# A change to a kernel

A Trainium2 kernel in raw Bass. Each change is traced through the code before it is run; then its result is given, and at the end why.

## The inputs

From the reference program:

~~~python
D_MODEL = 1024
BATCH = 1
SEQ = 256
DEPTH = 2
MIX_WIDTH = D_MODEL
GMLP_WIDTH = MIX_WIDTH // 2
N_GMLP_HEADS = 8
GMLP_HEAD_DIM = GMLP_WIDTH // N_GMLP_HEADS
CHUNK = 128
DIFF_WIDTH = MIX_WIDTH - GMLP_WIDTH
N_DIFF_HEADS = 4
DIFF_V_DIM = DIFF_WIDTH // N_DIFF_HEADS
DIFF_HEAD_DIM = DIFF_V_DIM // 2
BLOCK_Q = 128
IN_WIDTH = 2 * GMLP_WIDTH + 3 * DIFF_WIDTH
D_FF = ((8 * D_MODEL // 3 + 127) // 128) * 128
N_EXPERTS = 8
TOP_K = 2
D_FF_EXPERT = D_FF
N_DENSE = (DEPTH + 1) // 2
N_MOE = DEPTH // 2
N_MOD = 6
EPS = 1e-6
kernel_name = "hybrid_gmlp_diffattn_moe_adaln"
_drawn_inputs = setup_inputs
def setup_inputs(seed: int = 0) -> dict:
    key = jax.random.key(seed)
    ks = jax.random.split(key, 32)
    f32 = jnp.float32
    nrm = lambda k, shape, s: jax.random.normal(k, shape, f32) * s
    D = D_MODEL
    return {
        "x": nrm(ks[0], (BATCH, SEQ, D), 1.0),
        "c": nrm(ks[1], (BATCH, D), 1.0),
        "w_ada": nrm(ks[2], (DEPTH, D, N_MOD * D), 0.5 * D ** -0.5),
        "b_ada": nrm(ks[3], (DEPTH, N_MOD * D), 0.02),
        "norm1_g": 1.0 + nrm(ks[4], (DEPTH, D), 0.02),
        "norm2_g": 1.0 + nrm(ks[5], (DEPTH, D), 0.02),
        "w_in": nrm(ks[6], (DEPTH, D, IN_WIDTH), D ** -0.5),
        "w_out": nrm(ks[7], (DEPTH, MIX_WIDTH, D), MIX_WIDTH ** -0.5),
        "gmlp_vnorm_g": 1.0 + nrm(ks[8], (DEPTH, GMLP_WIDTH), 0.02),
        "gmlp_ws": nrm(ks[9], (DEPTH, N_GMLP_HEADS, CHUNK, CHUNK), CHUNK ** -0.5),
        "gmlp_bs": 1.0 + nrm(ks[10], (DEPTH, N_GMLP_HEADS, CHUNK), 0.1),
        "lam_q1": nrm(ks[11], (DEPTH, DIFF_HEAD_DIM), 0.1),
        "lam_k1": nrm(ks[12], (DEPTH, DIFF_HEAD_DIM), 0.1),
        "lam_q2": nrm(ks[13], (DEPTH, DIFF_HEAD_DIM), 0.1),
        "lam_k2": nrm(ks[14], (DEPTH, DIFF_HEAD_DIM), 0.1),
        "diff_subln_g": 1.0 + nrm(ks[15], (DEPTH, DIFF_V_DIM), 0.02),
        "ffn_w_gate": nrm(ks[16], (N_DENSE, D, D_FF), D ** -0.5),
        "ffn_w_up": nrm(ks[17], (N_DENSE, D, D_FF), D ** -0.5),
        "ffn_w_down": nrm(ks[18], (N_DENSE, D_FF, D), D_FF ** -0.5),
        "w_router": nrm(ks[19], (N_MOE, D, N_EXPERTS), D ** -0.5),
        "moe_w_gate": nrm(ks[20], (N_MOE, N_EXPERTS, D, D_FF_EXPERT), D ** -0.5),
        "moe_w_up": nrm(ks[21], (N_MOE, N_EXPERTS, D, D_FF_EXPERT), D ** -0.5),
        "moe_w_down": nrm(ks[22], (N_MOE, N_EXPERTS, D_FF_EXPERT, D), D_FF_EXPERT ** -0.5),
        "final_g": 1.0 + nrm(ks[23], (D,), 0.02),
    }
def setup_inputs(seed=0):
    import zlib
    import numpy as np
    out = dict(_drawn_inputs(seed))
    spreads = {}
    factors = {'norm1_g': 7.039,
     'norm2_g': 3.762,
     'gmlp_vnorm_g': 8.0,
     'lam_q1': 4.446,
     'lam_k1': 4.929,
     'lam_q2': 6.103,
     'lam_k2': 5.383,
     'diff_subln_g': 25.076,
     'final_g': 8.525}
    for name, (base, spread) in spreads.items():
        noise = np.random.default_rng([zlib.crc32(name.encode()), seed]).standard_normal(out[name].shape)
        drawn = base * np.exp(spread * noise) if base else spread * noise
        out[name] = __import__('jax').numpy.asarray(drawn.astype(out[name].dtype))
    for name, factor in factors.items():
        out[name] = (out[name] * factor).astype(out[name].dtype)
    return out
~~~

## The kernel

This version passes the check below. Parts that the changes do not touch are left out, as marked.

~~~python
import math
from contextlib import ExitStack
import numpy as np
import concourse.bass as bass
from concourse import mybir
from concourse.alu_op_type import AluOpType as ALU
ACT = mybir.ActivationFunctionType
AX = mybir.AxisListType
F32 = mybir.dt.float32
F32R = mybir.dt.float32r
I32 = mybir.dt.int32
U32 = mybir.dt.uint32
P = 128
D = 1024
KT = D // P
SEQ = 256
NT = SEQ // P
DEPTH = 2
GW = 512
NG = 8
GD = GW // NG
NH = 4
DV = 128
DH = 64
# ... lines 25 to 27 left out
FB = 256
NBLK = FF // FB
CB = 512
EPS = 1e-6
NEG = -1e30
RING = 11
NB = 3
NB_MOE = 6
CHUNK = 2048
# ... lines 37 to 39 left out
SLOTS = 96
# ... lines 41 to 45 left out
BY_HALF = [(0, 0), (1, 0), (0, 1), (1, 1)]
BY_TILE = [(0, 0), (0, 1), (1, 0), (1, 1)]
# ... lines 48 to 71 stand in the diff
                    s += [("gate", 0, b, 0), ("up", 0, b, 0)]
                if BESIDE_FFN[b]:
                    s.append(("ada", *BESIDE_FFN[b], 0))
# ... lines 75 to 87 left out
def trunk(nc, t, out):
    STREAM = chunk_stream()
    WHERE = {c: n for n, c in enumerate(STREAM)}
    ADA = [(c[1], c[2]) for c in STREAM if c[0] == "ada" and c[3] == 0]
    N0 = len(STREAM)
    EXPERT = expert_chunks()
# ... lines 94 to 110 left out
    with ctx:
# ... lines 112 to 121 left out
        raw = sb("raw", [P, RING, CHUNK])
        w_hi = sb("w_hi", [P, NB, SUB], F32R)
        w_lo = sb("w_lo", [P, NB, SUB], F32R)
        mod = sb("mod", [P, 6, D])
# ... lines 126 to 128 left out
        ones_r = sb("ones_r", [P, P], F32R)
        ident_r = sb("ident_r", [P, P], F32R)
        ident = ident_r[:, :].bitcast(F32)
# ... lines 132 to 135 left out
        ada_acc = sb("ada_acc", [P, 2, CB])
# ... lines 137 to 143 left out
        std = sb("std", [P, NT])
        rstd = sb("rstd", [P, NT])
# ... lines 146 to 151 left out
        hT_hi = sb("hT_hi", [P, KT, SEQ], F32R)
# ... lines 153 to 162 left out
        hT = sb("hT", [P, KT, SEQ], offset=base)
# ... lines 164 to 170 left out
        kT = sb("kT", [P, NH, SEQ], offset=at_mod + SC1 * D * 4)
# ... lines 172 to 177 left out
        h_tok = sb("h_tok", [P, NT, D], offset=zbase)
# ... lines 179 to 211 left out
        before = sb("before", [P, P], offset=o + FB * 4)
# ... lines 213 to 247 left out
        bank = [ctx.enter_context(nc.psum_tensor(f"bank{i}", [P, 512], F32)) for i in range(8)]
        def wait_quarter(engine, sems, stage, n):
            engine.wait_ge(sems[n % 2], 2 * stage + n // 2 + 1)
        def is_scale(i):
            return ADA[i][1] // 2 in (SC1, SC2)
# ... lines 253 to 263 stand in the diff
        def tr_bank(i, half, a):
# ... lines 265 to 273 left out
        def sum_bank(i):
# ... lines 275 to 280 stand in the diff
        def sem(name):
            return ctx.enter_context(nc.semaphore(name))
        chunk_in = [sem(f"chunk_in{i}") for i in range(RING)]
# ... lines 284 to 305 left out
        ada_mm = sem("ada_mm")
        ada_out = sem("ada_out")
        std_done = sem("std_done")
        h_scaled = sem("h_scaled")
        h_done = sem("h_done")
        h_own = sem("h_own")
        tr_mm = sem("tr_mm")
        tr_hi = sem("tr_hi")
        tr_lo = sem("tr_lo")
        in0_used = sem("in0_used")
        q_out = sem("q_out")
# ... lines 317 to 320 left out
        u_out = sem("u_out")
# ... lines 322 to 324 left out
        qk_out_a = sem("qk_out_a")
# ... lines 326 to 452 left out
        def _(sp):
# ... lines 454 to 457 left out
            sp.dma_start(gain[:, :], t["norm1_g"][0].partition_broadcast(P)).then_inc(gain0_in, 16)
            for n, c in enumerate(STREAM):
                if n >= RING:
                    ahead = n + 1 if c[0] == "gate" else n
                    if DIRECT[ahead - RING]:
                        sp.wait_ge(in0_used, direct_no(ahead - RING))
                    else:
# ... lines 465 to 471 stand in the diff
                  .then_inc(chunk_in[slot], 16)
                if n == 1:
                    sp.dma_start(x[:, :, :], t["x"][0].rearrange("(a p) d -> p a d", p=P)).then_inc(x_in, 16)
            def load_expert(e, turn):
                for j, (kind, b) in enumerate(EXPERT):
                    n = N0 + j
                    ahead = n + 1 if kind == "gate" else n
                    past = EXPERT[ahead - N0 - RING][0]
# ... lines 480 to 498 left out
        def _(pool):
# ... lines 500 to 511 left out
            pool.tensor_copy(ones_r[:, :], raw_ones[:, :]).then_inc(consts, 1)
# ... lines 513 to 515 left out
            def broadcast(dst, row, signal):
                pool.dma_start(dst, row.partition_broadcast(P)).then_inc(signal, 16)
            gains = [t["norm1_g"][0], t["norm2_g"][0], t["norm1_g"][1], t["norm2_g"][1], t["final_g"]]
# ... lines 519 to 530 stand in the diff
                    .then_inc(mixer_in, 16)
# ... lines 532 to 541 left out
            def v_scaled(layer):
                pool.wait_ge(vrstd_done, layer + 1)
                pool.wait_ge(vgain_in, 16 * (layer + 1))
                for a in range(NT):
                    va = z[:, a, GW:2 * GW]
                    vg = va.rearrange("p (g n) -> p g n", g=NG)
                    pool.tensor_tensor(vg, vg, gstat[:, NG * a:NG * a + NG].unsqueeze(2).to_broadcast([P, NG, GD]),
                                       ALU.mult).then_inc(v_step2, 1)
# ... lines 550 to 560 stand in the diff
            v_scaled(0)
            load_gain(2)
            pool.wait_ge(h_scaled, 5)
# ... lines 564 to 616 left out
        def _(act):
            steps = [0]
            def then(ins):
                steps[0] += 1
                ins.then_inc(act_step, 1)
                act.wait_ge(act_step, steps[0])
# ... lines 623 to 648 left out
            def row_square(i, a, half, junk):
# ... lines 650 to 652 left out
                if half == 0:
                    then(act.activation(mean0[:, a:a + 1], ssq[:, 0, a:a + 1], ACT.Identity,
                                        bias=eps_col[:, 0:1], scale=1.0 / D))
# ... lines 656 to 669 left out
            ada_no = [4]
            ada_seen = [4]
            def modulation_out(before_block=None):
                upto_block = ada_no[0] if before_block is None else before_block
                for i in range(ada_seen[0], upto_block):
                    if not is_scale(i):
                        act.wait_ge(ada_mm, i + 1)
                        act.activation(mod_block(i), sum_bank(i)[:, :], ACT.Copy).then_inc(ada_out, 1)
                ada_seen[0] = max(ada_seen[0], upto_block)
            def bias(i):
                layer, j = ADA[i]
                row = MOD_BLOCKS * layer + j
                if i >= 2:
                    act.wait_ge(bias_used, i - 1)
                act.activation(ada_bias[:, i % 2, :], b_rows[:, :], ACT.Copy, scale=ident[:, row:row + 1])\
                   .then_inc(bias_in, 1)
            def modulation_next():
                i = ada_no[0]
                ada_no[0] += 1
                modulation_out(i)
                if i + 2 < len(ADA):
                    bias(i + 2)
# ... lines 692 to 697 left out
            def transposed(i, half):
                act.wait_ge(tr_mm, 4 * i + 2 * half + 1)
                act.activation(hT[:, 4 * half:4 * half + 4, 0:P],
                               tr_bank(i, half, 0)[:, :].rearrange("p (k n) -> p k n", k=4), ACT.Copy).then_inc(tr_hi, 2)
# ... lines 702 to 721 left out
            for layer in range(DEPTH):
                if layer:
# ... lines 724 to 729 left out
                    row_square(2, 1, 1, h_tok)
                    tile_hi(3, 0, 1)
# ... lines 732 to 751 stand in the diff
                    if h >= 2:
                        act.wait_ge(at_mm, NH * layer + h - 1)
                    for m in range(2):
                        for a in range(NT):
                            cols = slice(0, P) if a == 0 else slice(P, 3 * P)
                            act.activation(prob(h, m, cols), score_bank(h, m)[:, cols], ACT.Exp,
                                           bias=st[:, 4 + 2 * m + a:5 + 2 * m + a], scale=DH ** -0.5,
                                           accum_out=st[:, 8 + 2 * m + a:9 + 2 * m + a]).then_inc(exp_done, 1)
                def head_out(h):
                    act.wait_ge(o_mm, NH * layer + h + 1)
                    for a in range(NT):
                        c0 = 2 * GW + DV * h
                        act.activation(z[:, a, c0:c0 + DV], bank[1][:, DV * a:DV * a + DV], ACT.Copy).then_inc(o_out, 1)
                    for a in range(NT):
                        c0 = 2 * GW + DV * h
# ... lines 767 to 769 left out
                def gates_gelu():
                    for a in range(NT):
                        c0 = CB * IN_ORDER[G_AT]
# ... lines 773 to 779 left out
                def head_roots():
                    act.wait_ge(osq_done, NT * NH * (layer + 1))
                    act.activation(gstat[:, 40:48], gstat[:, 32:40], ACT.Sqrt, bias=eps_col[:, 0:1],
                                   scale=1.0 / DV).then_inc(ostd_done, 1)
                def u_gelu():
                    block_done(U_AT)
# ... lines 786 to 792 stand in the diff
                    wait_chunk("out", n)
# ... lines 794 to 800 stand in the diff
                            modulation_out()
                    if piece == 6:
                        evacuate(Q_AT, q_out)
                    if piece == 8:
# ... lines 805 to 816 stand in the diff
                            act.activation(lam_exp[:, :, :], lam_sum[:, :, :], ACT.Exp).then_inc(lam_exps, 1)
# ... lines 818 to 837 left out
                head_out(3)
# ... lines 839 to 853 stand in the diff
                    row_square(1, 0, 0, h_tok)
                    row_square(1, 0, 1, h_tok)
                    row_square(1, 1, 0, h_tok)
# ... lines 857 to 970 left out
        def _(dve):
            steps = [0]
            def then(ins):
                steps[0] += 1
                ins.then_inc(dve_step, 1)
                dve.wait_ge(dve_step, steps[0])
# ... lines 977 to 984 left out
            ada_no = [0]
            ada_seen = [0]
            def modulation_out(upto_block=None):
                upto_block = ada_no[0] if upto_block is None else upto_block
                for i in range(ada_seen[0], upto_block):
                    layer, j = ADA[i]
                    src = sum_bank(i)
                    if is_scale(i):
                        dve.wait_ge(ada_mm, i + 1)
                        norm_no = 2 * layer + (j // 2 == SC2)
                        if norm_no == 0:
                            dve.wait_ge(gain0_in, 16)
                        else:
                            dve.wait_ge(gain_in, 16 * norm_no)
                        half = j % 2
                        dve.scalar_tensor_tensor(out=mod_block(i), in0=src[:, :], scalar=1.0,
                                                 in1=gain[:, CB * half:CB * half + CB], op0=ALU.add,
                                                 op1=ALU.mult).then_inc(ada_out, 1)
                        dve.wait_ge(ada_out, i + 1)
                        dve.sem_inc(gain_used, 1)
                    elif i < 4:
                        dve.wait_ge(ada_mm, i + 1)
                        dve.tensor_copy(mod_block(i), src[:, :]).then_inc(ada_out, 1)
                ada_seen[0] = max(ada_seen[0], upto_block)
            def ada_half(half, tiles=range(4)):
# ... lines 1010 to 1016 stand in the diff
                    dve.wait_ge(bias_in, i + 1)
                n = WHERE[("ada", layer, j, half)]
                dve.wait_ge(chunk_in[n % RING], landed(n))
                for q in tiles:
                    k = 4 * half + q
                    first = half == 0 and q == start
                    ins = dve.scalar_tensor_tensor(
                        out=acc, in0=raw[:, n % RING, CB * q:CB * q + CB], scalar=silu_c[:, k:k + 1],
                        in1=ada_bias[:, i % 2, :] if first else acc, op0=ALU.mult, op1=ALU.add)
                    if first:
                        ins.then_inc(bias_used, 1)
                        dve.wait_ge(bias_used, i + 1)
                    elif q < 3:
                        then(ins)
                    else:
                        ins.then_inc(split_done, 2)
                        dve.wait_ge(split_done, taken(n, 1))
                if half == 1 and tiles[-1] == 3:
                    ada_no[0] += 1
            def norm(i, a_piece, b_piece, dst, quarters=range(4)):
                order = BY_HALF if a_piece is not None else BY_TILE
                for n in quarters:
                    a, half = order[n]
                    if half == 0:
                        dve.wait_ge(std_done, NT * i + a + 1)
                        then(dve.reciprocal(rstd[:, a:a + 1], std[:, a:a + 1]))
                    cols = slice(CB * half, CB * half + CB)
                    by = gain[:, cols] if a_piece is None else mod[:, a_piece, cols]
                    dve.scalar_tensor_tensor(out=dst[:, a, cols], in0=x[:, a, cols], scalar=rstd[:, a:a + 1],
                                             in1=by, op0=ALU.mult, op1=ALU.mult)\
                       .then_inc(out_ready if a_piece is None else h_scaled, 1)
                    if b_piece is not None and n % 2:
                        dve.wait_ge(h_scaled, 4 * i + n + 1)
                        dve.tensor_tensor(dst[:, a, cols], dst[:, a, cols], mod[:, b_piece, cols], ALU.add).then_inc(h_own, 1)
# ... lines 1051 to 1066 left out
            def row_update(stage, order, n, src, piece):
# ... lines 1068 to 1076 left out
                dve.tensor_tensor(x[:, a, cols], x[:, a, cols], y_scaled[:, n % 2, :], ALU.add).then_inc((x_step, x_own)[a], 1)
            def transposed_lo(hi, lo, i, half):
                for a in range(NT):
                    dve.wait_ge(tr_hi, 4 * i + 2 * half + a + 1)
                    k0 = 4 * (1 - half if i in (1, 4) else half)
                    dve.tensor_tensor(lo[:, k0:k0 + 4, P * a:P * a + P],
                                      tr_bank(i, half, a)[:, :].rearrange("p (k n) -> p k n", k=4),
# ... lines 1084 to 1093 stand in the diff
                dve.tensor_copy(hT[:, 4 * half:4 * half + 4, P:2 * P],
                                tr_bank(i, half, 1)[:, :].rearrange("p (k n) -> p k n", k=4)).then_inc(tr_lo, 2)
            def in_lo(layer, piece):
                j, half, q = IN_ORDER[piece // 4], piece // 2 % 2, piece % 2
                n = WHERE[("in", layer, j, half)]
                split_lo(S_IN[layer] + piece, taken(n, q), raw[:, n % RING, q * SUB:(q + 1) * SUB], flat)
            def gu_lo(b, q):
                n = WHERE[("gate", 0, b, 0)]
# ... lines 1102 to 1131 stand in the diff
                        then(dve.tensor_tensor(lam_rows[:, 2 * i, :, :], lam_rows[:, 2 * i, :, :],
                                               lam_rows[:, 2 * i + 1, :, :], ALU.mult))
                        dve.tensor_reduce(lam_sum[:, i, :], lam_rows[:, 2 * i, :, :], axis=AX.X, op=ALU.add)\
# ... lines 1135 to 1142 left out
                def mixer_rows():
                    for g in range(2):
                        dve.wait_ge(ws_mm, 2 * layer + g + 1)
                        dve.tensor_tensor(wsT[:, 4 * g:4 * g + 4, :],
                                          bank[4 + g][:, :].rearrange("p (g n) -> p g n", g=4),
                                          upto[:, :].unsqueeze(1).to_broadcast([P, 4, P]), ALU.mult).then_inc(ws_out, 1)
                    dve.wait_ge(mixer_in, 48 * (layer + 1))
                    lam_init = 0.8 - 0.6 * math.exp(-0.3 * layer)
                    then(dve.tensor_scalar(subln[:, :], subln[:, :], 1.0 - lam_init, None, ALU.mult))
# ... lines 1152 to 1181 left out
                def head_turned(h):
# ... lines 1183 to 1185 left out
                    if h == 1:
                        dve.wait_ge(sc_mm, NH * (layer + 1))
                    dve.tensor_copy((aT, aT_odd)[h % 2][:, :], bank[7][:, 0:3 * P]).then_inc(at_out, 1)
                def out_lo(piece):
                    j, half = (piece // 2) % 2, 1 - piece // 4
                    n = WHERE[("out", layer, j, half)]
                    q = piece % 2
                    split_lo(S_OUT[layer] + piece, taken(n, q), raw[:, n % RING, q * SUB:(q + 1) * SUB], flat)
# ... lines 1194 to 1200 stand in the diff
                        copy_block(G_AT, g_out)
# ... lines 1202 to 1216 stand in the diff
                    if piece == 12:
# ... lines 1218 to 1240 left out
                dve.reciprocal(gstat[:, 0:16], gstat[:, 16:32]).then_inc(vrstd_done, 1)
                dve.wait_ge(ostd_done, layer + 1)
                dve.wait_ge(o_out, NT * NH * (layer + 1))
                then(dve.reciprocal(gstat[:, 48:56], gstat[:, 40:48]))
                for a in range(NT):
                    for h in range(NH):
                        oh = z[:, a, 2 * GW + DV * h:2 * GW + DV * h + DV]
# ... lines 1248 to 1253 stand in the diff
                for half in range(2):
                    dve.wait_ge(vm_mm, 2 * layer + half + 1)
                    for g in range(4):
                        gg = 4 * half + g
# ... lines 1258 to 1268 stand in the diff
                        dve.wait_ge(split_used, S_OUT[layer] + 6)
                    elif a == 0:
                        dve.wait_ge(out_tile, layer + 1)
                    else:
                        dve.wait_ge(split_used, S_OUT[layer] + 8)
# ... lines 1274 to 1291 stand in the diff
                    gu_lo(0, 1)
                    row_norm(1, 1, 0, 1, SC2, SH2, h_tok)
                    row_norm(1, 2, 1, 0, SC2, SH2, h_tok)
# ... lines 1295 to 1465 left out
            def mix_quarter(n):
                a, half = BY_TILE[n]
                cols = slice(CB * half, CB * half + CB)
                both = y_pairs[a][:, 0, cols]
# ... lines 1470 to 1494 left out
        def _(pe):
            def three(dst, a_hi, a_lo, b_hi, b_lo, first, last):
                pe.matmul(dst, a_hi, b_hi, start=first, stop=False)
                pe.matmul(dst, a_lo, b_hi, start=False, stop=False)
                return pe.matmul(dst, a_hi, b_lo, start=False, stop=last)
            ada_no = [4]
            def ada_first(i, half):
                dst = bank[7 - i % 2][:, :]
                if half == 0 and i >= 2:
# ... lines 1504 to 1516 stand in the diff
                layer, j = ADA[i]
                pe.wait_ge(split_done, taken(WHERE[("ada", layer, j, 1)], 1))
                pe.wait_ge(ada_out, i)
                pe.matmul(sum_bank(i)[:, :], ones_r[:, :].bitcast(F32), ada_acc[:, i % 2, :], start=True, stop=True)\
                  .then_inc(ada_mm, 1)
# ... lines 1522 to 1531 left out
            def h_transposes(i, norm_no, half):
                transposes(i, half, lambda a, k: h_tok[:, a, P * k:P * k + P],
                           lambda a: wait_quarter(pe, (h_done, h_own), norm_no, 2 * half + a))
            def tile_turned(i, a, half):
                wait_rows(pe, (h_done, h_own), i - 1, a, half)
                for k in range(4):
                    last = pe.transpose(tr_bank(i, half, a)[:, P * k:P * k + P],
                                        h_tok[:, a, P * (4 * half + k):P * (4 * half + k) + P], ident[:, :])
                last.then_inc(tr_mm, 1)
            def turned(layer, part):
# ... lines 1542 to 1558 stand in the diff
                    pe.wait_ge(ada_out, ada_no[0])
                    tile_turned(3, 0, 0)
                def scores(h):
                    for a in range(NT):
                        for m in range(2):
                            dst = score_bank(h, m)
# ... lines 1565 to 1593 left out
                def mixer_turned():
                    pe.wait_ge(mixer_in, 48 * (layer + 1))
                    for half in range(2):
                        for g in range(4):
# ... lines 1598 to 1603 stand in the diff
                    if a == 1 and t >= 1:
                        pe.wait_ge(done[t - 1], NT * layer + 1)
                def direct(t, sub, a, kk):
# ... lines 1607 to 1613 stand in the diff
                    pe.wait_ge(split_done, taken(WHERE[("in", layer, IN_ORDER[t], sub // 2)], sub % 2))
# ... lines 1615 to 1621 stand in the diff
                if layer:
                    pe.wait_ge(tr_lo, 4 * 3 + 1)
# ... lines 1624 to 1627 left out
                    pe.wait_ge(tr_lo, 4 * 3 + 3)
# ... lines 1629 to 1650 stand in the diff
                        pe.wait_ge(k_out, NT * (layer + 1))
                        pe.wait_ge(ws_out, 2 * (layer + 1))
                        turned(layer, 1)
                    if piece == 10:
                        pe.wait_ge(qk_out_a, 3 * (layer + 1))
# ... lines 1656 to 1673 left out
                    if piece == 19:
# ... lines 1675 to 1681 stand in the diff
                            n = WHERE[("in", 0, IN_ORDER[t], sub // 2)]
                            pe.wait_ge(chunk_in[n % RING], landed(n))
# ... lines 1684 to 1697 left out
                def mix_tile(a, k):
                    c0 = P * k if k < 4 else 2 * GW + P * (k - 4)
# ... lines 1700 to 1741 left out
                if BESIDE_IN[layer][4]:
                    ada_sum()
# ... lines 1744 to 1751 stand in the diff
                out_piece(7, [1])
# ... lines 1753 to 1940 left out
~~~

## The check

Each version is built for the chip and then run in the instruction-level simulator with its race detector on. The run must end, and the outputs must be finite and agree with the reference within bounds. A version can fail by a data race, a semaphore race, a deadlock, NaN or inf, wrong values, a read of memory that it has not written, or a refusal by the build. The simulator fills memory that was never written with NaN and refuses most reads of bytes that still belong to an earlier tile.

## Change 1, to the kernel above

~~~diff
--- before.py
+++ after.py
@@ -48,24 +48,34 @@
 SH1, SC1, G1, SH2, SC2, G2 = range(6)
 IN_ORDER = [2, 3, 4, 1, 0]
 Q_AT, K_AT, V_AT, G_AT, U_AT = range(5)
-BESIDE_IN = [[(0, 4), (0, 5), (0, 6), (0, 7), (0, 8)], [(1, 9), (1, 10), (1, 11), None, None]]
-BESIDE_OUT = [(0, 9), None]
+BESIDE_IN = [[(0, 4), (0, 5), (0, 6), (0, 7), (0, 8), (0, 9)], [(1, 9), (1, 10), (1, 11), None, None]]
 BESIDE_FFN = [(0, 10), (0, 11), (1, 0), (1, 1), (1, 2), (1, 3), (1, 4), (1, 5), (1, 6), (1, 7), (1, 8), None]
 FIRST_ADA = [2, 0, 3, 1]
+FIRST_TILE = [2, 2, 0, 2]
+START_READS = [(i, half) for i in range(4) if FIRST_TILE[i] for half in range(2)]
+IN_PIECES = [[(0, 0), (0, 1), (1, 0), (1, 1), (0, 2), (0, 3), (1, 2), (1, 3)] + [(t, s) for t in range(2, 5) for s in range(4)],
+             [(t, s) for t in range(5) for s in range(4)]]
+IN0_DONE = [3, 4, 6, 8, 10]
 WARM_HEAD, WARM_NORM, WARM_ROUTER, WARM_WAIT = 8, 16, 4, 8
 def chunk_stream():
-    s = [("ada", 0, j, half) for j in FIRST_ADA for half in range(2)]
+    s = [("ada", 0, j, half) for j in FIRST_ADA[:2] for half in range(2)]
+    for t in range(2):
+        s.append(("in", 0, IN_ORDER[t], 0))
+        s += [("ada", 0, FIRST_ADA[2 + t], half) for half in range(2)]
     for layer in range(DEPTH):
         for t, j in enumerate(IN_ORDER):
             for half in range(2):
+                if (layer, half) == (0, 0) and t < 2:
+                    continue
                 s.append(("in", layer, j, half))
-                if BESIDE_IN[layer][t]:
+                if layer == 0 and t < 3:
+                    s += [("ada", *BESIDE_IN[0][t if t < 2 else 2 + half], both) for both in range(2)]
+                elif layer == 0:
+                    s.append(("ada", *BESIDE_IN[0][t + 1], half))
+                elif BESIDE_IN[layer][t]:
                     s.append(("ada", *BESIDE_IN[layer][t], half))
         s += [("out", layer, 0, 1), ("out", layer, 1, 1)]
-        for j in range(2):
-            if BESIDE_OUT[layer]:
-                s.append(("ada", *BESIDE_OUT[layer], j))
-            s.append(("out", layer, j, 0))
+        s += [("out", layer, 0, 0), ("out", layer, 1, 0)]
         if layer == 0:
             for b in range(NBLK + 1):
                 if b < NBLK:
@@ -253,11 +263,15 @@
         def mod_block(i):
             piece, half = divmod(ADA[i][1], 2)
             return mod[:, piece, CB * half:CB * half + CB]
-        def in_bank(t, a):
+        def in_bank(layer, t, a):
+            if layer == 0 and t == K_AT:
+                return bank[2 + a]
             return bank[(2 * t + a) % 3]
         def score_bank(h, m):
             return bank[3 + 2 * (h % 2) + m]
-        def qk_bank(part, a):
+        def qk_bank(layer, part, a):
+            if layer == 0 and part == 0:
+                return bank[6 + a]
             return bank[(3, 6, 4, 5)[2 * part + a]]
         def out_bank(j, a):
             return bank[(1, 3, 0, 2)[2 * j + a]]
@@ -275,6 +289,8 @@
             layer, j = ADA[i]
             if i < 4:
                 return bank[7 - i % 2]
+            if (layer, j) in BESIDE_IN[0]:
+                return bank[(0, 0, 0, 2, 7, 7)[BESIDE_IN[0].index((layer, j))]]
             if (layer, j) in BESIDE_IN[layer][:3]:
                 return bank[(2 * BESIDE_IN[layer].index((layer, j)) + 1) % 3]
             return bank[7]
@@ -465,7 +481,9 @@
                         sp.wait_ge(split_done, freed(ahead - RING, STREAM[ahead - RING][0]))
                     for past in STREAM[max(n - RING, 0):ahead - RING + 1]:
                         if past[0] == "ada" and (past[1], past[2]) in ADA[:4]:
-                            sp.wait_ge(start_read, 2 * ADA.index((past[1], past[2])) + past[3] + 1)
+                            read = (ADA.index((past[1], past[2])), past[3])
+                            if read in START_READS:
+                                sp.wait_ge(start_read, START_READS.index(read) + 1)
                 slot, _ = slot_count(c[0], n)
                 src = chunk_source(c)
                 sp.dma_start(raw[:, slot, :].rearrange("p (k n) -> p k n", n=src.shape[2]), src)\
@@ -519,12 +537,6 @@
             def load_gain(i):
                 pool.wait_ge(gain_used, 2 * i)
                 broadcast(gain[:, :], gains[i], gain_in)
-            def shift_h(i, dst, piece, quarters=(0, 2)):
-                for n in quarters:
-                    a, half = BY_HALF[n]
-                    pool.wait_ge(h_scaled, 4 * i + n + 1)
-                    cols = slice(CB * half, CB * half + CB)
-                    pool.tensor_tensor(dst[:, a, cols], dst[:, a, cols], mod[:, piece, cols], ALU.add).then_inc(h_done, 1)
             def load_mixer(layer):
                 pool.dma_start(ws_raw[:, :, :], t["gmlp_ws"][layer].rearrange("g a b -> a g b")).then_inc(mixer_in, 16)
                 pool.dma_start(bsT[:, :], t["gmlp_bs"][layer].rearrange("g a -> a g"), allow_slow_non_contiguous=True)\
@@ -550,11 +562,11 @@
                     pool.wait_ge(v_step2, NT * layer + a + 1)
                     pool.tensor_tensor(va, va, vgain[:, :], ALU.mult).then_inc(v_done, 1)
             pool.wait_ge(consts, 6)
+            pool.wait_ge(ada_out, 4)
             for i, name in enumerate(("lam_q1", "lam_k1", "lam_q2", "lam_k2")):
                 broadcast(lam_rows[:, i, :, :], t[name].rearrange("l n -> (l n)"), lam_in)
             load_mixer(0)
             pool.dma_start(w_route[:, :, :], t["w_router"][0].rearrange("(k p) e -> p k e", p=P)).then_inc(route_in, 16)
-            shift_h(0, h_tok, SH1)
             load_gain(1)
             load_vgain(0)
             v_squares(0)
@@ -732,20 +744,21 @@
                     tile_hi(3, 1, 0)
                 else:
                     std_of_rows(0, h_tok)
-                    for i in range(2, 5):
-                        bias(i)
+                    bias(2)
+                    bias(3)
                     transposed(0, 0)
+                    bias(4)
                     bias(5)
                 def block_done(t):
                     if layer == 0:
-                        act.wait_ge(in0_used, 2 * (t + 1))
+                        act.wait_ge(in0_used, IN0_DONE[t])
                     else:
                         act.wait_ge(split_used, S_IN[layer] + 4 * (t + 1))
                 def evacuate(t, signal):
                     block_done(t)
                     c0 = CB * IN_ORDER[t]
                     for a in range(NT):
-                        act.activation(z[:, a, c0:c0 + CB], in_bank(t, a)[:, :], ACT.Copy).then_inc(signal, 1)
+                        act.activation(z[:, a, c0:c0 + CB], in_bank(layer, t, a)[:, :], ACT.Copy).then_inc(signal, 1)
                 def exponentials(h):
                     st = hstat[:, h % 2, :]
                     act.wait_ge(negmax, NH * layer + h + 1)
@@ -786,7 +799,7 @@
                     act.wait_ge(at_mm, NH * (layer + 1))
                     for a in range(NT):
                         c0 = CB * IN_ORDER[U_AT]
-                        act.activation(z[:, a, c0:c0 + CB], in_bank(U_AT, a)[:, :], ACT.Gelu_apprx_tanh).then_inc(u_out, 1)
+                        act.activation(z[:, a, c0:c0 + CB], in_bank(layer, U_AT, a)[:, :], ACT.Gelu_apprx_tanh).then_inc(u_out, 1)
                 def out_hi(piece):
                     j, half = (piece // 2) % 2, 1 - piece // 4
                     n = WHERE[("out", layer, j, half)]
@@ -794,7 +807,9 @@
                     q = piece % 2
                     split_hi(S_OUT[layer] + piece, raw[:, n % RING, q * SUB:(q + 1) * SUB], flat)
                 for piece in range(20):
-                    if piece >= 4 and piece % 4 == 0:
+                    if layer == 0 and piece in (4, 7, 9, 11, 13, 17):
+                        modulation_next()
+                    if layer and piece >= 4 and piece % 4 == 0:
                         if BESIDE_IN[layer][piece // 4 - 1]:
                             modulation_next()
                         else:
@@ -805,12 +820,12 @@
                         for a in range(NT):
                             act.wait_ge(qk_mm, 4 * layer + a + 1)
                             act.activation(qT[:, :, P * a:P * a + P],
-                                           qk_bank(0, a)[:, :].rearrange("p (h n) -> p h n", h=NH), ACT.Copy).then_inc(qk_out_a, 1)
+                                           qk_bank(layer, 0, a)[:, :].rearrange("p (h n) -> p h n", h=NH), ACT.Copy).then_inc(qk_out_a, 1)
                     if piece == 10:
                         evacuate(K_AT, k_out)
                     if piece == 12:
                         act.wait_ge(qk_mm, 4 * layer + NT + 2)
-                        act.activation(kT[:, :, P:2 * P], qk_bank(1, 1)[:, :].rearrange("p (h n) -> p h n", h=NH),
+                        act.activation(kT[:, :, P:2 * P], qk_bank(layer, 1, 1)[:, :].rearrange("p (h n) -> p h n", h=NH),
                                        ACT.Copy).then_inc(qk_out_a, 1)
                         if layer == 0:
                             act.wait_ge(lam_dots, 1)
@@ -839,15 +854,11 @@
                 head_roots()
                 u_gelu()
                 transposed_hi(hT_hi, 3 * layer + 1, 0)
-                if BESIDE_IN[layer][4]:
-                    modulation_next()
                 then(act.activation(scratch[:, :], eps_col[:, :], ACT.Sqrt))
                 for piece in range(2, 8):
                     out_hi(piece)
                     if piece == 3:
                         transposed_hi(hT_hi, 3 * layer + 1, 1)
-                    if piece == 6 and BESIDE_OUT[layer]:
-                        modulation_next()
                 modulation_out()
                 if layer == 0:
                     gu_hi(0, 0)
@@ -1010,7 +1021,7 @@
                 i = ada_no[0]
                 layer, j = ADA[i]
                 acc = ada_acc[:, i % 2, :]
-                start = 2 if i < 4 else 0
+                start = FIRST_TILE[i] if i < 4 else 0
                 if half == 0 and tiles[0] == start:
                     if i >= 2:
                         dve.wait_ge(ada_mm, i - 1)
@@ -1084,10 +1095,7 @@
                                       hi[:, k0:k0 + 4, P * a:P * a + P].bitcast(F32),
                                       ALU.subtract).then_inc(tr_lo, 1)
             def beside(i, piece):
-                if i == 0:
-                    if piece == 2:
-                        transposed(0, 1)
-                elif piece == 2:
+                if i and piece == 2:
                     tile_lo(i, 1, 1)
             def transposed(i, half):
                 dve.wait_ge(tr_mm, 4 * i + 2 * half + 2)
@@ -1102,30 +1110,53 @@
                 split_lo(S_FFN + split_in_block(b, q), taken(n, q), gu_raw(n, q), pairs)
             dve.wait_ge(silu_c_done, 1)
             dve.wait_ge(pool_step, 5)
-            for n in range(4):
-                for half in range(2):
-                    ada_half(half, (2, 3))
-                modulation_out(n)
-                if n == 2:
-                    dve.wait_ge(ada_out, 2)
-                    norm(0, SC1, SH1, h_tok, range(2))
+            def first_scaled(half):
+                cols = slice(CB * half, CB * half + CB)
+                dve.wait_ge(ada_out, 2 * half + 1)
+                for a in range(NT):
+                    if half == 0:
+                        dve.wait_ge(std_done, a + 1)
+                        then(dve.reciprocal(rstd[:, a:a + 1], std[:, a:a + 1]))
+                    dve.scalar_tensor_tensor(out=h_tok[:, a, cols], in0=x[:, a, cols], scalar=rstd[:, a:a + 1],
+                                             in1=mod[:, SC1, cols], op0=ALU.mult, op1=ALU.mult).then_inc(h_scaled, 1)
+            def first_shifted(half):
+                cols = slice(CB * half, CB * half + CB)
+                dve.wait_ge(ada_out, 2 * half + 2)
+                for a in range(NT):
+                    dve.wait_ge(h_scaled, 2 * half + a + 1)
+                    dve.tensor_tensor(h_tok[:, a, cols], h_tok[:, a, cols], mod[:, SH1, cols], ALU.add)\
+                       .then_inc((h_done, h_own)[a], 1)
+            ada_half(0, (2, 3))
+            ada_half(1, (2, 3))
+            modulation_out(1)
+            ada_half(0, (2, 3))
+            ada_half(1, (2, 3))
+            first_scaled(0)
+            modulation_out(2)
+            first_shifted(0)
             transposed(0, 0)
-            modulation_out()
+            ada_half(0, range(4))
+            ada_half(1, range(4))
+            modulation_out(3)
+            first_scaled(1)
+            ada_half(0, (2, 3))
+            ada_half(1, (2, 3))
+            modulation_out(4)
+            first_shifted(1)
+            transposed(0, 1)
             dve.wait_ge(consts, 6)
             for layer in range(DEPTH):
                 dve.wait_ge(ada_out, ada_no[0])
-                if layer == 0:
-                    norm(0, SC1, SH1, h_tok, range(2, 4))
                 def block_done(t):
                     if layer == 0:
-                        dve.wait_ge(in0_used, 2 * (t + 1))
+                        dve.wait_ge(in0_used, IN0_DONE[t])
                     else:
                         dve.wait_ge(split_used, S_IN[layer] + 4 * (t + 1))
                 def copy_block(t, signal):
                     block_done(t)
                     c0 = CB * IN_ORDER[t]
                     for a in range(NT):
-                        dve.tensor_copy(z[:, a, c0:c0 + CB], in_bank(t, a)[:, :]).then_inc(signal, 1)
+                        dve.tensor_copy(z[:, a, c0:c0 + CB], in_bank(layer, t, a)[:, :]).then_inc(signal, 1)
                 def lambda_dots():
                     dve.wait_ge(lam_in, 64)
                     for i in range(2):
@@ -1194,7 +1225,7 @@
                 for piece in range(20):
                     t, half, q = piece // 4, piece // 2 % 2, piece % 2
                     if piece % 4 == 0 and t >= 2:
-                        modulation_out(ada_no[0] - (1 if BESIDE_IN[layer][t - 1] else 0))
+                        modulation_out(ada_no[0] - (1 if layer == 0 or BESIDE_IN[layer][t - 1] else 0))
                     if piece == 14:
                         copy_block(V_AT, v_out)
                     if piece == 18:
@@ -1202,15 +1233,18 @@
                     if layer and piece > 1:
                         in_lo(layer, piece)
                     beside(3 * layer, piece)
-                    if BESIDE_IN[layer][t]:
+                    if piece == (8, 7)[layer]:
+                        mixer_rows()
+                    if layer == 0 and piece < 12:
+                        if piece >= 4:
+                            ada_half(piece % 2, range(4))
+                    elif layer == 0 or BESIDE_IN[layer][t]:
                         ada_half(half, (2 * q, 2 * q + 1))
-                    if piece == 3 and layer == 0:
+                    if piece == 6 and layer == 0:
                         lambda_dots()
-                    if piece == 7:
-                        mixer_rows()
                     if piece == 11:
                         dve.wait_ge(qk_mm, 4 * layer + NT + 1)
-                        dve.tensor_copy(kT[:, :, 0:P], qk_bank(1, 0)[:, :].rearrange("p (h n) -> p h n", h=NH))\
+                        dve.tensor_copy(kT[:, :, 0:P], qk_bank(layer, 1, 0)[:, :].rearrange("p (h n) -> p h n", h=NH))\
                            .then_inc(qk_out_v, 1)
                         if layer == 0:
                             lambdas()
@@ -1248,6 +1282,8 @@
                         dve.scalar_tensor_tensor(out=oh, in0=oh, scalar=gstat[:, 48 + NH * a + h:49 + NH * a + h],
                                                  in1=subln[:, :], op0=ALU.mult, op1=ALU.mult).then_inc(ob_done, 1)
                 transposed_lo(hT_hi, hT_lo, 3 * layer + 1, 0)
+                if layer == 0:
+                    modulation_out(ada_no[0] - 1)
                 out_lo(2)
                 out_lo(3)
                 dve.wait_ge(u_out, NT * (layer + 1))
@@ -1258,11 +1294,7 @@
                         ug = z[:, :, GD * gg:GD * gg + GD]
                         dve.scalar_tensor_tensor(out=ug, in0=bank[6 + half][:, 2 * GD * g:2 * GD * g + 2 * GD].rearrange("p (a n) -> p a n", a=NT),
                                                  scalar=bsT[:, gg:gg + 1], in1=ug, op0=ALU.add, op1=ALU.mult).then_inc(ua_done, 1)
-                if BESIDE_OUT[layer]:
-                    ada_half(0, (0, 1))
                 transposed_lo(hT_hi, hT_lo, 3 * layer + 1, 1)
-                if BESIDE_OUT[layer]:
-                    ada_half(0, (2, 3))
                 def out_update(order, n):
                     a, half = order[n]
                     if half == 0:
@@ -1274,18 +1306,14 @@
                     row_update(2 * layer, order, n, out_bank(half, a), G1)
                 for piece in range(4, 8):
                     out_lo(piece)
-                    if piece < 6 and BESIDE_OUT[layer]:
-                        ada_half(1, (0, 1) if piece == 4 else (2, 3))
                     if piece == 5:
-                        modulation_out(ada_no[0] - (1 if BESIDE_OUT[layer] else 0))
-                dve.wait_ge(ada_out, ada_no[0] - (1 if BESIDE_OUT[layer] else 0))
+                        modulation_out()
+                dve.wait_ge(ada_out, ada_no[0])
                 if layer == 0:
                     gu_lo(0, 0)
                     out_update(BY_TILE, 0)
-                    modulation_out()
                     out_update(BY_TILE, 1)
                     out_update(BY_TILE, 2)
-                    dve.wait_ge(ada_out, ada_no[0])
                     row_norm(1, 0, 0, 0, SC2, SH2, h_tok)
                     out_update(BY_TILE, 3)
                     tile_lo(2, 0, 0)
@@ -1504,13 +1532,15 @@
                     pe.wait_ge(ada_out, i - 1)
                 n = WHERE[("ada", *ADA[i], half)]
                 pe.wait_ge(chunk_in[n % RING], landed(n))
-                for q in range(2):
+                for q in range(FIRST_TILE[i]):
                     last = pe.matmul(dst, silu_b[:, half, q, :], raw[:, n % RING, CB * q:CB * q + CB],
                                      start=(half == 0 and q == 0), stop=False)
-                last.then_inc(start_read, 1)
+                if FIRST_TILE[i]:
+                    last.then_inc(start_read, 1)
                 if half == 1:
                     pe.wait_ge(split_done, taken(n, 1))
-                    pe.matmul(dst, ones_r[:, :].bitcast(F32), ada_acc[:, i % 2, :], start=False, stop=True).then_inc(ada_mm, 1)
+                    pe.matmul(dst, ones_r[:, :].bitcast(F32), ada_acc[:, i % 2, :], start=FIRST_TILE[i] == 0,
+                              stop=True).then_inc(ada_mm, 1)
             def ada_sum():
                 i = ada_no[0]
                 ada_no[0] += 1
@@ -1542,17 +1572,16 @@
                 for a in range(NT):
                     for h in range(NH):
                         c0 = 2 * GW + NH * DV * part + DV * h
-                        last = pe.transpose(qk_bank(part, a)[:, P * h:P * h + P], z[:, a, c0:c0 + DV], ident[:, :])
+                        last = pe.transpose(qk_bank(layer, part, a)[:, P * h:P * h + P], z[:, a, c0:c0 + DV], ident[:, :])
                     last.then_inc(qk_mm, 1)
             pe.wait_ge(consts, 6)
             pe.wait_ge(first_in, 16)
             pe.transpose(bank[6][:, 0:KT], c_rows[:, :], ident[0:KT, 0:KT]).then_inc(c_mm, 1)
             pe.wait_ge(silu_b_done, 1)
-            for n in range(4):
+            for n in range(2):
                 for half in range(2):
-                    if (n, half) == (3, 1):
-                        h_transposes(0, 0, 0)
                     ada_first(n, half)
+            h_transposes(0, 0, 0)
             for layer in range(DEPTH):
                 if layer:
                     keep_warm(WARM_NORM, 6)
@@ -1598,6 +1627,8 @@
                             last = pe.transpose(bank[4 + half][:, P * g:P * g + P], ws_raw[:, 4 * half + g, :], ident[:, :])
                         last.then_inc(ws_mm, 1)
                 def bank_free(t, a):
+                    if layer == 0 and t == K_AT:
+                        return
                     done = (q_out, k_out, v_out, g_out)
                     if a == 0 and t >= 2:
                         pe.wait_ge(done[t - 2], NT * (layer + 1))
@@ -1607,7 +1638,7 @@
                     n = WHERE[("in", 0, IN_ORDER[t], sub // 2)]
                     k = 2 * sub + kk
                     c0 = CB * (k % 4)
-                    return pe.matmul(in_bank(t, a)[:, :], hT[:, k, P * a:P * a + P], raw[:, n % RING, c0:c0 + CB],
+                    return pe.matmul(in_bank(layer, t, a)[:, :], hT[:, k, P * a:P * a + P], raw[:, n % RING, c0:c0 + CB],
                                      start=(k == 0), stop=(k == KT - 1))
                 def split_piece(piece, t, sub, a):
                     s = S_IN[layer] + piece
@@ -1615,7 +1646,7 @@
                     for kk in range(2):
                         k = 2 * sub + kk
                         cols = slice(CB * kk, CB * kk + CB)
-                        last = three(in_bank(t, a)[:, :], hT_hi[:, k, P * a:P * a + P],
+                        last = three(in_bank(layer, t, a)[:, :], hT_hi[:, k, P * a:P * a + P],
                                      hT_lo[:, k, P * a:P * a + P], hi_of(s)[:, cols], lo_of(s)[:, cols],
                                      k == 0, k == KT - 1)
                     return last
@@ -1629,22 +1660,31 @@
                     split_piece(0, 0, 0, 1).then_inc(split_used, 1)
                     split_piece(1, 0, 1, 1).then_inc(split_used, 1)
                 for piece in range(20):
-                    t, sub = piece // 4, piece % 4
-                    if sub == 1 and t in (1, 2, 3) and BESIDE_IN[layer][t - 1]:
+                    t, sub = IN_PIECES[layer][piece]
+                    if layer == 0 and piece == 2:
+                        ada_first(2, 0)
+                        ada_first(2, 1)
+                    if layer == 0 and piece == 3:
+                        ada_first(3, 0)
+                        ada_first(3, 1)
+                    if piece == (7, 5)[layer]:
+                        pe.wait_ge(q_out, NT * (layer + 1))
+                        ada_sum()
+                    if piece in (9, 13) or (layer, piece) == (0, 11):
                         pe.wait_ge((q_out, k_out, v_out)[t - 1], NT * (layer + 1))
                         ada_sum()
                     if layer == 0:
-                        if piece in (0, 2):
-                            pe.wait_ge(tr_hi, 2 + sub)
-                            pe.wait_ge(tr_lo, 2 + sub)
-                        if piece == 1:
+                        if piece == 4:
                             h_transposes(0, 0, 1)
+                        if piece in (0, 4):
+                            pe.wait_ge(tr_hi, 4 if piece else 2)
+                            pe.wait_ge(tr_lo, 4 if piece else 2)
                     elif piece == 2:
                         tile_turned(3, 1, 1)
                         pe.wait_ge(tr_lo, 4 * 3 + 4)
-                    if piece == 3:
+                    if piece == (8, 3)[layer]:
                         mixer_turned()
-                    if piece == 5:
+                    if piece == (7, 5)[layer]:
                         pe.wait_ge(q_out, NT * (layer + 1))
                         turned(layer, 0)
                     if piece == 9:
@@ -1675,7 +1715,7 @@
                         head_values(2)
                         head_map(3)
                     if sub == 0:
-                        if t >= 2 and BESIDE_IN[layer][t - 2]:
+                        if t >= (3, 2)[layer] and BESIDE_IN[layer][t - 2]:
                             pe.wait_ge(ada_out, ada_no[0])
                     if layer == 0:
                         if sub % 2 == 0:
@@ -1744,8 +1784,6 @@
                 pe.wait_ge(tr_lo, 4 * tr + 4)
                 out_piece(4)
                 out_piece(5)
-                if BESIDE_OUT[layer]:
-                    ada_sum()
                 out_piece(6, [0])
                 out_piece(7, [0]).then_inc(out_tile, 1)
                 out_piece(6, [1])
~~~

### Trace

1. Hunks in order.
- Tables: `BESIDE_IN[0]` grows to six, `BESIDE_OUT` goes, `FIRST_TILE`, `START_READS`, `IN_PIECES`, `IN0_DONE` arrive, and `chunk_stream` is reordered.
- Banks: `in_bank` and `qk_bank` take `layer` (K of layer 0 in banks 2, 3; q transposes in 6, 7); `sum_bank` gives 0, 0, 0, 2, 7, 7.
- SP: `start_read` counts by `START_READS`.
- Pool: `shift_h` removed, a wait `ada_out` >= 4 added.
- ACT: bias order, `IN0_DONE`, `modulation_next` at pieces 4, 7, 9, 11, 13, 17, two later calls removed.
- DVE: `first_scaled` and `first_shifted` replace `norm(0, ...)`; `ada_half` moves to whole halves at pieces 4 to 11; `mixer_rows` moves to 8.
- PE: `ada_first(2)` and `ada_first(3)` move to pieces 2 and 3; `ada_sum` at 7, 9, 11, 13; transposes moved.

2. Stream by hand. Indices 0-3 are ada (0,2) and (0,0); 4 is in-block 2 half 0; 5, 6 ada (0,3); 7 in-block 3 half 0; 8, 9 ada (0,1); 10 in-block 2 half 1; 11, 12 ada (0,4); 13 in-block 3 half 1; 14, 15 ada (0,5); then in-block 4 with (0,6) and (0,7). `ADA` is therefore (0,2), (0,0), (0,3), (0,1), (0,4), (0,5), (0,6), (0,7), (0,8), (0,9). Does PE free direct chunks in stream order? Its pieces go (0,0)(0,1), (1,0)(1,1), (0,2)(0,3), (1,2)(1,3): releases of 4, 7, 10, 13. Two pieces per release give Q done at 3, K at 4, then 6, 8, 10, which is `IN0_DONE`.

3. Does block 2, with no PE tiles, still work? `for q in range(FIRST_TILE[i])` is empty, `start_read` is skipped, and the closing matmul has `start=FIRST_TILE[i] == 0`, so it overwrites bank 7. On DVE `start` is 0, `range(4)[0]` is 0, and the bias enters at q = 0. The SP side skips (2, half) because it is not in `START_READS`, while `split_done` still guards the raw slot. Sound.

4. Prelude counts. `modulation_out(1)` raises `ada_out` to 1 and `first_scaled(0)` waits 1; `first_shifted(0)` waits 2; half 1 waits 3 and 4. `h_scaled` goes 1, 2, 3, 4 against waits 1, 2, 3, 4. `first_shifted` gives `h_done` 1 and `h_own` 1 for half 0, then 2 and 2; `wait_quarter` asks exactly `2*0 + n//2 + 1`. The removed `shift_h` gave `h_done` two increments, and DVE now gives two. PE reaches `ada_first(2)` after pieces 0 and 1, which need only `tr_hi`, `tr_lo` >= 2 and chunk 4; nothing there depends on blocks 2 and 3. This part drains.

5. PSUM in layer 0. The sum of block 4 goes to bank 0 after `q_out` >= 2, when Q has left banks 0 and 1. V sits in banks 1 and 2, so blocks 5 and 6 in bank 0 do not touch it; piece 12 waits `ada_out` >= 7 before G opens bank 0, and piece 16 waits 8 before U opens bank 2. V tile 1 in bank 2 waits `k_out` >= 1, the K tile evacuated from bank 2. Banks 6, 7 for the q transposes: `ada_sum` at piece 7 waits `ada_out` >= 4 first. `tr_bank` and the later `ada_sum` are left out, so an overlap of the half-1 transposes with banks 2, 3 cannot be settled from the page.

6. Can ACT's new schedule keep up with PE's sums? ACT starts with `ada_no = [4]`, and `modulation_next` calls `modulation_out(i)`, which drains every block below i:
- piece 4: i = 4, range(4, 4) is empty, then `bias(6)` waits `bias_used` >= 5, given at DVE piece 4.
- piece 6: `evacuate(Q_AT, q_out)` waits `in0_used` >= 3, given by PE piece 5.
- piece 7: i = 5, block 4, `act.wait_ge(ada_mm, 5)`. PE piece 7 waits `q_out` >= 2, already given at ACT piece 6, then sums block 4. Met. `bias(7)` waits `bias_used` >= 6, DVE piece 6.
- piece 8: `qk_mm` 1 and 2 from `turned(0, 0)` in PE piece 7. Met.
- piece 9: i = 6, range(5, 6), block 5. `ADA[5]` is (0,5), 5 // 2 = 2, which is G1 and not a scale, so `act.wait_ge(ada_mm, 6)` is issued.

7. Who gives the sixth `ada_mm`? Four come from `ada_first` 0 to 3, the fifth from `ada_sum` at piece 7, the sixth from `ada_sum` at piece 9. Piece 9 is (2, 1) in `IN_PIECES[0]`, so t = 2 and the line before that sum is `pe.wait_ge((q_out, k_out, v_out)[t - 1], NT * (layer + 1))`, which is `k_out` >= 2.

8. Who gives `k_out`? The printed producer is ACT's `if piece == 10: evacuate(K_AT, k_out)`. That call stands one trip after piece 9 in the same instruction stream. The Trainium skill's architecture page gives each engine its own instruction stream and program counter, synchronised through semaphores; the strict FIFO queue of ScalarE in its PSUM page offers no way past a blocked wait. So ACT waits at piece 9 for PE, and PE waits at piece 9 for ACT's piece 10.

9. Could anything break the cycle? The old loop called `modulation_next` at 4, 8, 12 and 16: block 5 was awaited at piece 12, after the K evacuation at 10. The new call at 9 precedes it. `ada_mm` is raised only by the PE sums printed, and the left-out `ada_sum` stands after the piece-10 test, later in PE's stream. `ada_seen` could only have been advanced by an earlier `modulation_out`, which would wait for the same count sooner. The cycle holds on every schedule.

10. The rest of the machine follows: DVE at piece 10 opens block 7 with `dve.wait_ge(ada_mm, 6)` and stops as well.

11. Remaining places. DVE `mixer_rows` at piece 8 waits `ws_mm` from PE piece 8, which comes before the stuck wait. `load_gain(1)` waits `gain_used` >= 2, given by blocks 0 and 2. The pool wait on `ada_out` >= 4 depends on neither mixer nor lambda data. DVE's count over layer 0's `for piece in range(20)` is blocks 4 to 7 in pieces 4 to 11, then 8 and 9, six in all.

12. Weighing: the ACT–PE cycle over `ada_mm` 6 and `k_out` 2 in layer 0 is certain from printed lines. The unseen `tr_bank` is only a possibility, and nothing printed shows a race before the stop. The forecast is a hang in layer 0 around piece 9.

Verdict before the run: it deadlocks (chance of passing: 4 in 100).

### Result

The version deadlocked.

~~~text
DeadlockException: Deadlock detected!
simulate(): machine quiescent with 25 timeline(s) still parked — deadlock:
  core 0 I-1064: parked on SemWait { wait: SyncWait { sync_type: semaphore, id: 133, ant_name: Some("ada_mm"), wait_mode: sem_ge_imm, wait_value: Some(6), wait_reg: None }, receive_overhead_ns: 8 }
  core 0 I-200: parked on SemWait { wait: SyncWait { sync_type: semaphore, id: 142, ant_name: Some("in0_used"), wait_mode: sem_ge_imm, wait_value: Some(5), wait_reg: None }, receive_overhead_ns: 0 }
  core 0 I-2789: parked on SemWait { wait: SyncWait { sync_type: semaphore, id: 133, ant_name: Some("ada_mm"), wait_mode: sem_ge_imm, wait_value: Some(6), wait_reg: None }, receive_overhead_ns: 11 }
[cut]
~~~

## Trying a fix

Steps 7 and 8 found this fault: I-1064's `ada_mm` 6 fits ACT's drain of block 5 at piece 9, ahead of the `k_out` that PE's sum needs. The same slip recurs at ACT piece 11: block 6's sum stands behind PE piece 10's `qk_out_a` >= 3, given at ACT piece 12.

~~~diff
--- before.py
+++ after.py
@@ -808,5 +808,5 @@
                     split_hi(S_OUT[layer] + piece, raw[:, n % RING, q * SUB:(q + 1) * SUB], flat)
                 for piece in range(20):
-                    if layer == 0 and piece in (4, 7, 9, 11, 13, 17):
+                    if layer == 0 and piece in (4, 7, 11, 13, 16, 17):
                         modulation_next()
                     if layer and piece >= 4 and piece % 4 == 0:
~~~

Block 5 is drained after the K evacuation, block 6 after the kT copy, and block 7 at piece 16, where the kernel before the change already waited for PE's piece-13 sum. Six calls remain; `bias(8)` and `bias(9)` still precede DVE pieces 12 and 16. PE piece 12 now awaits `ada_out` 7 from ACT piece 13, so a left-out wait there could close another cycle. The unseen `tr_bank` might also hide a PSUM race. Passing looks more likely than not. Chance of passing: 72 in 100.

The patched version passed the check.

The pass confirms that the reordered drains end and give agreeing results in the simulator (the patched version was not run on a chip). The patch cures the fault. It gives up the early drains of blocks 5 to 7, with `bias(8)` to `bias(10)` behind them. No run tested the piece-11 cycle or the move to 16 alone. Raising `k_out` before the call at piece 9 and ACT's third `qk_out_a` before the one at piece 11 would also break these two cycles. That was not run, and whether the call at piece 13 could then stay rests on left-out lines.

## Why change 1 failed

The rule comes from the code's semaphores and in-order streams: an engine must not wait, earlier in its own stream, on something whose producer needs a later instruction of that stream. The calls at pieces 12 and 16 kept to it before the change, since each stood behind ACT's release that PE needed.

A chip runs the same semaphores and per-engine streams, so it would hang too (not run).

The trace in hindsight. Steps 6 to 8 decided it, and step 10's prediction for DVE fits the second parked wait on `ada_mm`, I-2789. Step 8 is likely off by a piece: it has PE waiting at piece 9, but `bank_free` asks `k_out` >= 1 before V's tile 1, which belongs to piece 8 (its call is not printed), and likely holds PE there first. The forecast does not change. The trace did not go on to ACT's call at piece 11, where the code shows the same slip.

The stream order, the `IN0_DONE` values, the `ada_out` thresholds 4, 7 and 8 and the bias counts all come out as written.

Step 5 left `tr_bank` open because its lines are not printed, and a later `ada_sum`, which step 9 put after the piece-10 test, is in left-out lines. The deadlock does not settle where that sum stands. The patched version passes with the same bank choices, which answers step 5's doubt for the simulator only.

To carry over. When calls that drain a producer's results move earlier in one engine's loop, find for each drained count the semaphores the producer waits on up to that point of its stream. Check that whatever this engine must do for them, directly or through another engine, stands before the new position, not a trip later.
